# A change to a kernel

A Trainium2 kernel in Tile. Each change is traced through the code before it is run; then its result is given, and at the end why.

## The inputs

From the reference program:

~~~python
D_MODEL = 1024
BATCH = 1
SEQ = 1024
DEPTH = 1
DEC_BATCH = 8
DEC_SEQ = 8
PAST_LEN = 8192
PAGE_SIZE = 128
MIX_WIDTH = D_MODEL
W_A = MIX_WIDTH // 4
W_B = MIX_WIDTH // 4
W_C = MIX_WIDTH // 4
W_D = MIX_WIDTH - W_A - W_B - W_C
CONV_W = 4
RG_HEADS = 4
RG_HD = W_A // RG_HEADS
RG_C = 8.0
SSD_HEAD_DIM = 64
SSD_HEADS = W_B // SSD_HEAD_DIM
SSD_GROUPS = 2
SSD_STATE = 64
SSD_CHUNK = 64
SSD_BC = SSD_GROUPS * SSD_STATE
SSD_CONV_CH = W_B + 2 * SSD_BC
GDN_HEAD_DIM = 64
GDN_HEADS = W_C // GDN_HEAD_DIM
GDN_CHUNK = 64
GDN_CONV_CH = 3 * W_C
S5_GROUP = 16
S5_GROUPS = W_D // S5_GROUP
S5_STATE = 64
ALPHA = (2.0 * DEPTH) ** 0.25
BETA_OUT = (8.0 * DEPTH) ** -0.25
IN_SPLITS = (W_A, W_A,
             SSD_CONV_CH, SSD_HEADS, W_B,
             GDN_CONV_CH, GDN_HEADS, GDN_HEADS, W_C,
             W_D, W_D)
IN_COLS = sum(IN_SPLITS)
kernel_name = "hybrid_rglru_ssd_gdn_s5_step"
F32 = jnp.float32
_first_inputs = setup_inputs
_narrow_inputs = setup_inputs
~~~

The reference program's inputs, by name, type and shape:

~~~text
x_prompt: float32 [1, 1024, 1024]
x_sample: float32 [8, 8, 1024]
cache_rglru_conv: float32 [1, 8, 3, 256]
state_rglru: float32 [1, 8, 256]
cache_ssd_conv: float32 [1, 8, 3, 512]
state_ssd: float32 [1, 8, 4, 64, 64]
cache_gdn_conv: float32 [1, 8, 3, 768]
state_gdn: float32 [1, 8, 4, 64, 64]
state_s5_re: float32 [1, 8, 16, 64]
state_s5_im: float32 [1, 8, 16, 64]
w_in: float32 [1, 1024, 2828]
w_out: float32 [1, 1024, 1024]
ln_g: float32 [1, 1024]
ln_b: float32 [1, 1024]
rg_conv_w: float32 [1, 4, 256]
rg_conv_b: float32 [1, 256]
rg_gate_a_w: float32 [1, 4, 64, 64]
rg_gate_a_b: float32 [1, 256]
rg_gate_x_w: float32 [1, 4, 64, 64]
rg_gate_x_b: float32 [1, 256]
rg_lambda: float32 [1, 256]
ssd_conv_w: float32 [1, 4, 512]
ssd_conv_b: float32 [1, 512]
ssd_dt_bias: float32 [1, 4]
ssd_a_log: float32 [1, 4]
ssd_d: float32 [1, 4]
ssd_norm_w: float32 [1, 256]
gdn_conv_w: float32 [1, 4, 768]
gdn_conv_b: float32 [1, 768]
gdn_dt_bias: float32 [1, 4]
gdn_a_log: float32 [1, 4]
gdn_norm_w: float32 [1, 64]
s5_lambda_re: float32 [1, 16, 64]
s5_lambda_im: float32 [1, 16, 64]
s5_log_dt: float32 [1, 16]
s5_b_re: float32 [1, 16, 64, 16]
s5_b_im: float32 [1, 16, 64, 16]
s5_c_re: float32 [1, 16, 16, 64]
s5_c_im: float32 [1, 16, 16, 64]
s5_d: float32 [1, 256]
s5_glu_w: float32 [1, 256, 256]
s5_glu_b: float32 [1, 256]
~~~

## The kernel

This version passes the check below. Parts that the changes do not touch are left out, as marked.

~~~python
import math
from contextlib import ExitStack
import concourse.bass as bass
import concourse.tile as tile
from concourse import mybir
from concourse._compat import with_exitstack
F32 = mybir.dt.float32
F32R = mybir.dt.float32r
F16 = mybir.dt.float16
BF = mybir.dt.bfloat16
I32 = mybir.dt.int32
AF = mybir.ActivationFunctionType
OP = mybir.AluOpType
AX = mybir.AxisListType.X
PS = bass.MemoryType.PSUM
DR = bass.MemoryType.DRAM
P = 128
NP = 1024
NS = 64
T = NP + NS
CL = NP + 88
SW = CL + 3
NB = 8
ALPHA = 2.0 ** 0.25
BLOCKS = ((0, 320), (320, 704), (704, 1088))
C_AX, C_AG, C_XBC, C_DT, C_BG, C_QKV, C_BD, C_CG, C_DU, C_DG = (
    0, 256, 512, 1024, 1028, 1284, 2052, 2060, 2316, 2572)
def seqs(ap):
    return ap.rearrange("p (b e) -> p b e", e=11)
def toks(ap):
    return ap.rearrange("p (b e) -> p b e", e=8)
@with_exitstack
def hybrid_step(ctx, tc, I, O, dbg=None):
# ... lines 34 to 37 left out
    V = nc.vector
    G = nc.gpsimd
    tt, ts, stt = V.tensor_tensor, V.tensor_scalar, V.scalar_tensor_tensor
    I = {k: v[0] if k not in ("x_prompt", "x_sample") else v for k, v in I.items()}
    con = ctx.enter_context(tc.tile_pool(name="con", bufs=1))
    xp = ctx.enter_context(tc.tile_pool(name="xp", bufs=1))
    wp = ctx.enter_context(tc.tile_pool(name="wp", bufs=4))
    sm = ctx.enter_context(tc.tile_pool(name="sm", bufs=8))
    bp = ctx.enter_context(tc.tile_pool(name="bp", bufs=2))
    cs = ctx.enter_context(tc.tile_pool(name="cs", bufs=6))
    cc = ctx.enter_context(tc.tile_pool(name="cc", bufs=2))
    dp_ = tc.tile_pool(name="dp", bufs=11, reuse_waits="tile")
    dp = dp_.__enter__()
    pg = ctx.enter_context(tc.tile_pool(name="pg", bufs=2, space=PS))
    pm = ctx.enter_context(tc.tile_pool(name="pm", bufs=3, space=PS))
    dr = ctx.enter_context(tc.tile_pool(name="dr", bufs=1, space=DR))
    uid = [0]
    def nm(s):
        uid[0] += 1
        return f"{s}_{uid[0]}"
    def const(shape, dt=F32, name="c"):
        n = nm(name)
        return con.tile(shape, dt, name=n, tag=n)
    def early(shape, dt=F32, name="c"):
        n = nm(name)
        return dp.tile(shape, dt, name=n, tag=n, bufs=1)
    def strip(pool, dt=F32, name="s"):
        return pool.tile([P, SW], dt, name=nm(name), tag="s")
    def tmp(name="t", dt=F32):
        return bp.tile([P, 256], dt, name=nm(name), tag="t")
    def small(shape, dt=F32, name="m"):
        n = 4 * math.prod(shape[1:])
        return sm.tile(shape, dt, name=nm(name), tag="m%d" % n, bufs={144: 5, 72: 1, 64: 4, 48: 2}.get(n, 8))
    banks = {"b": 2, "i": 3, "s": 1}
    turn = [0]
    def bank(name="p", tag="b"):
        if tag == "e":
            tag = "bisibi"[turn[0] % 6]
            turn[0] += 1
        return pm.tile([P, 512], F32, name=nm(name), tag=tag, bufs=banks[tag])
    def run(g):
        for _ in g:
            pass
    def merge(*streams):
        live = [[g, 0.0, w] for g, w in streams]
        while live:
            e = min(live, key=lambda e: e[1] / e[2])
            try:
                c = next(e[0])
                e[1] += c
                yield c
            except StopIteration:
                live.remove(e)
    def dump(name, ap):
        if dbg is not None and name in dbg:
            nc.sync.dma_start(dbg[name], ap)
    def bc(ap, n):
        return ap.unsqueeze(2).to_broadcast([ap.shape[0], ap.shape[1], n])
    def row(a):
        return a.rearrange("(o d) -> o d", o=1)
    xs2 = I["x_sample"].rearrange("b j d -> (b j) d")
    xp2 = I["x_prompt"][0]
    def load_x(i, x):
        n = NS if i == 0 else P
        nc.sync.dma_start(x[:n, :1024], xs2 if i == 0 else xp2[P * (i - 1):P * i])
        return x, n
    w_in = I["w_in"].rearrange("(k p) e -> p k e", p=P)
    lo_eng = [V]
    def load_w(parts, kn=4, pool=None):
        n = sum(b - a for a, b in parts)
        his, los = [], []
        if pool is not None:
            kp = 8 if 8 * n <= SW else 4
            big = [[strip(pool, F32R, name=nm_)[:, :kp * n].rearrange("p (k n) -> p k n", k=kp) for _ in range(8 // kp)] for nm_ in ("wh", "wl")]
        for k0 in range(0, 8, kn):
            wr = wp.tile([P, 536], F32, name=nm("wr"), tag="wr", bufs=2)
# ... lines 114 to 118 left out
            if pool is None:
                hv_, lv = (wp.tile([P, 536], F32R, name=nm(t), tag=t)[:, :kn * n].rearrange("p (k n) -> p k n", k=kn) for t in ("wh", "wl"))
# ... lines 121 to 139 left out
    def add_rows(key, src, n, w):
        rows[key] = at[0]
        G.dma_start(prm[at[0]:at[0] + n, :w], src)
        at[0] += n
# ... lines 144 to 162 left out
    xh = xp.tile([P, 8, T], F32R, name="xh", tag="xh")
    xl = xp.tile([P, 8, T], F32R, name="xl", tag="xl")
    def x_tile(i):
        x, n = load_x(i, strip(cs, name="x"))
        c0 = 0 if i == 0 else NS + P * (i - 1)
        for q in range(2):
            px = bank("px", "e")
            pv = px.rearrange("p (k t) -> p k t", k=4)
            for k in range(4):
                kk = 4 * q + k
                tr(pv[:, k, :n], x[:n, kk * P:(kk + 1) * P], idf[:n, :n])
            act(xh[:, 4 * q:4 * q + 4, c0:c0 + n], pv[:, :, :n], AF.Copy)
            tt(xl[:, 4 * q:4 * q + 4, c0:c0 + n], pv[:, :, :n], xh[:, 4 * q:4 * q + 4, c0:c0 + n].bitcast(F32), OP.subtract)
    pcol = const([P, off[6]], F32, "pcol")
    def columns():
        pps = bank("pps", "e")
        for t in range(6):
            tr(pps[:, off[t]:off[t + 1]], prm[:nrow[t], t * P:(t + 1) * P], idf[:nrow[t], :nrow[t]])
        V.tensor_copy(pcol, pps[:, :off[6]])
        for t0, r0, r1_ in ((0, 0, 5), (2, 0, 5), (4, 0, 5), (0, n768, n768 + 5), (2, n768, n768 + 5), (0, n512, nhalf)):
            z = pcol[:, off[t0]:off[t0 + 2]].rearrange("p (t r) -> p t r", t=2)[:, :, r0:r1_]
            ts(z, z, 0.5, None, op0=OP.mult)
        act(nega, hv[:, 8:16], AF.Exp)
        ts(nega, nega, -1.0, None, op0=OP.mult)
    nega = const([P, 8], F32, "nega")
    tiles_of = {"gdn_conv_w": 6, "ssd_conv_w": 4, "rg_conv_w": 2}
    def col(key, i):
        j, t = divmod(i, tiles_of.get(key, 6))
        c = off[t] + rows[key] + j
        return pcol[:, c:c + 1]
    def cached(key, i):
        c = off[i] + rows[key]
        return pcol[:, c:c + 24].rearrange("p (b e) -> p b e", e=3)
    def gemm_block(w, a, b, evac):
        whi, wlo = w
        ps = pg.tile([P, 512], F32, name=nm("pg"), tag="g")
        o = ps[:, :b - a]
        for k in range(8):
            mm(o, whi[k], xh[:, k, a:b], start=(k == 0), stop=False)
            mm(o, whi[k], xl[:, k, a:b], start=False, stop=False)
            mm(o, wlo[k], xh[:, k, a:b], start=False, stop=(k == 7))
        evac(a, b, o)
    def gemm_ch(c0, evac):
        w = load_w([(c0, c0 + P)])
        for a, b in BLOCKS:
            gemm_block(w, a, b, evac)
            yield 3.7
    flip = [0]
    def copy_out(dst, src):
        flip[0] += 1
        if flip[0] % 4:
            act(dst, src, AF.Copy)
        else:
            V.tensor_copy(dst, src)
    def gemm_strip(c0, key, i, pool):
        s = strip(pool, name="z")
        G.memset(s[:, 0:3], 0.0)
        G.tensor_copy(seqs(s[:, 1027:SW])[:, :, 0:3], cached(key, i))
        def evac(a, b, o):
            if a == 0:
                copy_out(seqs(s[:, 1027:SW])[:, :, 3:11], toks(o[:, :NS]))
                copy_out(s[:, 3:3 + b - NS], o[:, NS:])
            else:
                copy_out(s[:, 3 + a - NS:3 + b - NS], o)
        yield from gemm_ch(c0 + P * i, evac)
        return s
    def conv(s, wkey, bkey, i, nt):
        acc = strip(cc, name="acc")
        act(acc[:, :CL], s[:, :CL], AF.Identity, bias=col(bkey, i), scale=col(wkey, i))
        for j in range(1, 4):
            stt(acc[:, :CL], s[:, j:j + CL], col(wkey, j * nt + i), acc[:, :CL], OP.mult, OP.add)
        return acc
    def keep_tail(s, dst):
        G.tensor_copy(dst[:, 0:3], s[:, 1024:1027])
        G.tensor_copy(dst[:, 3:27].rearrange("p (b e) -> p b e", e=3), seqs(s[:, 1027:SW])[:, :, 8:11])
    def silu_compact(s, acc):
        a0, s0 = seqs(acc[:, NP:CL])[:, :, 3:11], toks(s[:, 0:NS])
        act(s0, a0, AF.Tanh)
        act(s[:, NS:T], acc[:, :NP], AF.Tanh)
        stt(s0, s0, 1.0, a0, OP.add, OP.mult)
        stt(s[:, NS:T], s[:, NS:T], 1.0, acc[:, :NP], OP.add, OP.mult)
    def new_tails():
        return tmp("tails")[:, :162].rearrange("p (t e) -> p t e", e=27)
    def store_tails(gt, nt, oi):
        t = 0
        while t < nt:
            n = min(2, nt - t)
            pt = bank("pt")
            for j in range(n):
                tr(pt[:27, j * P:(j + 1) * P], gt[:, t + j], idf)
            o = tmp("tl")
            copy_out(o[:27, :n * P], pt[:27, :n * P])
            nc.sync.dma_start(O[oi][0, 0, :, t * P:(t + n) * P], o[0:3, :n * P])
            nc.sync.dma_start(O[oi + 8][0].rearrange("b r c -> (b r) c")[:, t * P:(t + n) * P], o[3:27, :n * P])
            t += n
# ... lines 258 to 295 left out
    def rsqrt_fine(o, x, n):
        b = small([P, n], name="b")
        V.tensor_copy(b, x.bitcast(I32))
        ts(b, b, -0.5, 1597463007.0, op0=OP.mult, op1=OP.add)
        y = small([P, n], I32, name="y")
        V.tensor_copy(y, b)
        y = y.bitcast(F32)
        for i in range(4):
            tt(b, y, y, OP.mult)
            tt(b, b, x, OP.mult)
            ts(b, b, -0.5, 1.5, op0=OP.mult, op1=OP.add)
            tt(o if i == 3 else y, y, b, OP.mult)
    ud_d = [dr.tile([P, 8, 136], F32, name=f"dud{i}", tag=f"dud{i}") for i in range(2)]
    def load_s5():
        for i, key in enumerate(("ssd_dt_bias", "gdn_dt_bias", "ssd_a_log", "gdn_a_log", "ssd_d")):
            nc.sync.dma_start(hv[:, 4 * i:4 * i + 4], row(I[key]).to_broadcast([P, 4]))
        for j, key in enumerate(("s5_lambda_re", "s5_lambda_im")):
            nc.sync.dma_start(s5in[:8, j * P:(j + 1) * P], I[key].rearrange("(q g) n -> q (g n)", g=2))
        nc.sync.dma_start(s5in[:8, 256:258], I["s5_log_dt"].rearrange("(q g) -> q g", g=2))
        for j, key in enumerate(("s5_c_re", "s5_c_im")):
            for g in range(2):
                nc.sync.dma_start(s5in[:, 258 + j * P + g * 64:258 + j * P + g * 64 + 64], I[key].rearrange("(q g) i n -> g q i n", g=2)[g])
        nc.sync.dma_start(s5in[:, 514:770], row(I["s5_d"]).to_broadcast([P, 256]))
        for j, key in enumerate(("state_s5_re", "state_s5_im")):
            nc.sync.dma_start(s5in[:64, 770 + j * P:770 + (j + 1) * P], I[key].rearrange("b (q g) n -> (b q) (g n)", g=2))
    def u_tiles():
# ... lines 322 to 334 left out
        for i in range(2):
            nc.sync.dma_start(ud_d[i], us[i])
            U = strip(dp, name="U")[:, :T].rearrange("p (g c) -> p g c", g=8)
# ... lines 338 to 341 left out
    bg_d = dr.tile([9, P, 256], F32, name="bgd", tag="bgd")
    def gemm_tok():
        whi, wlo = load_w([(C_DT, C_DT + 260), (C_BD, C_BD + 8)], 2, cs)
        for i in range(9):
            c0 = 0 if i == 0 else NS + P * (i - 1)
            ps = pg.tile([P, 512], F32, name=nm("pg"), tag="g")
            o = ps[:, :268]
            for k in range(8):
                mm(o, xh[:, k, c0:c0 + P], whi[k], start=(k == 0), stop=False)
                mm(o, xl[:, k, c0:c0 + P], whi[k], start=False, stop=False)
                mm(o, xh[:, k, c0:c0 + P], wlo[k], start=False, stop=(k == 7))
            z = strip(cs, name="bg")
            t, g = z[:, :268], z[:, 268:524]
            act(t, o, AF.Copy)
# ... lines 356 to 360 left out
    def decays(x, bias, na):
        xb = small([P, 9, 4], name="xb")
        tt(xb, x, bias.rearrange("p (o h) -> p o h", o=1).to_broadcast([P, 9, 4]), OP.add)
        d = softplus(xb.rearrange("p a b -> p (a b)"), 36)
        dt = const([P, 9, 4], F32, "dt")
        V.tensor_copy(dt.rearrange("p a b -> p (a b)"), d)
        da = small([P, 9, 4], name="da")
        tt(da, dt, na.rearrange("p (o h) -> p o h", o=1).to_broadcast([P, 9, 4]), OP.mult)
        daf = da.rearrange("p a b -> p (a b)")
        ps = bank("ac")
        mm(ps[:, 4:36], tri, daf[:, 4:36], start=True, stop=True)
        mm(ps[:, 0:4], tris, daf[:, 0:4], start=True, stop=True)
        mm(ps[:, 44:76], ones, daf[:, 4:36], start=True, stop=True)
        mm(ps[:, 40:44], seqm, daf[:, 0:4], start=True, stop=True)
        ac = const([P, 9, 4], F32, "ac")
        acf = ac.rearrange("p a b -> p (a b)")
        V.tensor_copy(acf, ps[:, 0:36])
        nac = const([P, 9, 4], F32, "nac")
        nacf = nac.rearrange("p a b -> p (a b)")
        ts(nacf, acf, -1.0, None, op0=OP.mult)
        ea = const([P, 9, 4], F32, "ea")
        act(ea, ac, AF.Exp)
        el = const([P, 9, 4], F32, "el")
        act(el.rearrange("p a b -> p (a b)"), ps[:, 40:76], AF.Exp)
        ed = const([P, 9, 4], F32, "ed")
        tt(ed.rearrange("p a b -> p (a b)"), ps[:, 40:76], nacf, OP.add)
        act(ed, ed, AF.Exp)
        return dt, ac, nac, ea, el, ed
    def chunk_cols(ti):
        return (0, NS) if ti == 0 else (NS + P * (ti - 1), P)
    magic = 1.5 * 2.0 ** 23
    yd_d = [dr.tile([P, 8, 136], F32, name=f"ydd{i}", tag=f"ydd{i}") for i in range(2)]
    zd_d = [dr.tile([P, T], F32, name=f"zdd{i}", tag=f"zdd{i}") for i in range(2)]
    def s5(dp):
        def dk(name):
            return dp.tile([P, 512], F32, name=nm(name), tag="k", bufs=4)
        def dt_(name):
            return dp.tile([P, 512], F32, name=nm(name), tag="w", bufs=4)
        def cmul(o, a, b, sh, e0=V, e1=V, conj=False):
            n = math.prod(sh)
            d = {1: "p (a) -> p a", 2: "p (a b) -> p a b", 3: "p (a b c) -> p a b c"}[len(sh)]
            kw = dict(zip("abc", sh))
            for j, (u, v, op) in enumerate((((a[0], b[0]), (a[1], b[1]), OP.add if conj else OP.subtract),
                                            ((a[0], b[1]), (a[1], b[0]), OP.subtract if conj else OP.add))):
                x, y = (dt_("cm")[:, :n].rearrange(d, **kw) for _ in range(2))
                e0.tensor_tensor(x, *u, OP.mult)
                e1.tensor_tensor(y, *v, OP.mult)
                e0.tensor_tensor(o[j], x, y, op)
# ... lines 409 to 462 left out
        def pr2(t, a, b):
            return t[:, 0, a:b], t[:, 1, a:b]
# ... lines 465 to 492 left out
        u4 = small([P, 2, 8], name="u4")
        cmul((u4[:, 0], u4[:, 1]), (u2[:, 0], u2[:, 1]), (u2[:, 0], u2[:, 1]), [8])
        u8 = early([P, 2, 8], F32, "u8")
        cmul((u8[:, 0], u8[:, 1]), (u4[:, 0], u4[:, 1]), (u4[:, 0], u4[:, 1]), [8])
        sq = small([P, 2, 8], name="sq")
        tt(sq, u8, u8, OP.mult)
        nr = small([P, 8], name="nr")
        tt(nr, sq[:, 0], sq[:, 1], OP.add)
        ts(nr, nr, -0.5, 1.5, op0=OP.mult, op1=OP.add)
        for j in range(2):
            tt(u8[:, j], u8[:, j], nr, OP.mult)
        ck = dk("ck")
        ctr = ck[:, 0:384].rearrange("p (r m) -> p r m", r=3)
        pc = bank("s5c", "e")
        for j in range(2):
            tr(pc[:, j * P:(j + 1) * P], s5in[:, 258 + j * P:258 + (j + 1) * P], idf)
        V.tensor_copy(ctr[:, 0:2], pc[:, :256].rearrange("p (a b) -> p a b", a=2))
        ts(ctr[:, 2], pc[:, P:256], -1.0, None, op0=OP.mult)
        drow = s5in[:, 514:770]
        kk = dk("kk")
        kst, dm = kk[:, :256], kk[:, 256:]
        G.affine_select(dm.rearrange("p (g i) -> p g i", i=16), drow.rearrange("p (g i) -> p g i", i=16), pattern=[[0, 16], [1, 16]],
                        compare_op=OP.is_equal, fill=0.0, base=112, channel_multiplier=-1)
        kv = kst.rearrange("p (q g i) -> p q g i", q=8, g=2)
        dv = dm.rearrange("p (q g i) -> p q g i", q=8, g=2)
        hin = early([P, 2, 64], F32, "hin")
        ph = bank("hin", "e")
        for j, key in enumerate(("state_s5_re", "state_s5_im")):
            tr(ph[:, j * 64:(j + 1) * 64], s5in[:64, 770 + j * P:770 + (j + 1) * P], idf[:64, :64])
        V.tensor_copy(hin, ph[:, :P].rearrange("p (a b) -> p a b", a=2))
        sf = early([P, 2, 72], F32, "sf")
        cd = dk("cd").rearrange("p (r q g i) -> p r q g i", r=2, q=8, g=2)
        G.memset(cd, 0.0)
        for r_ in range(2):
            for g in range(2):
                sl = slice(g * 64, (g + 1) * 64)
                G.tensor_copy(cd[sl, r_, :, g], ctr[sl, 2 * r_].rearrange("p (q i) -> p q i", i=16))
        def sums(hf):
            q0 = 4 * hf
            ab = strip(dp, name="ab")[:, :1024].rearrange("p (r q s j) -> p r q s j", r=2, q=4, s=8)
            pe = [pwr[:, r_, q0:q0 + 4].unsqueeze(3).to_broadcast([P, 4, 8, 16]) for r_ in range(2)]
            be = [bb[:, r_, q0:q0 + 4].unsqueeze(2).to_broadcast([P, 4, 8, 16]) for r_ in range(2)]
            cmul((ab[:, 0], ab[:, 1]), pe, be, [4, 8, 16])
            abf = ab.rearrange("p r q s j -> p r q (s j)")
            lg = strip(dp, name="lg")[:, :1024].rearrange("p (r q m) -> p r q m", r=2, q=4)
            for r_ in range(2):
                pl = bank("lg", "e")
                for q in range(4):
                    tr(pl[:, q * P:(q + 1) * P], abf[:, r_, q], idf)
                act(lg[:, r_].rearrange("p q m -> p (q m)"), pl, AF.Copy)
            pkk = bank("kst", "e")[:, :P].rearrange("p (q m) -> p q m", q=4)
            for q in range(4):
                for r_ in range(2):
                    mm(pkk[:, q], abf[:, r_, q], cd[:, r_, q0 + q].rearrange("p g i -> p (g i)"), start=(r_ == 0), stop=(r_ == 1))
            tt(kv[:, q0:q0 + 4].rearrange("p q g i -> p q (g i)"), pkk, dv[:, q0:q0 + 4].rearrange("p q g i -> p q (g i)"), OP.add)
            return lg
        def lags(hf):
            tz = strip(dp, name="tz")[:, :1024].rearrange("p (g t i) -> p g t i", g=8, t=8)
            for tp in range(2):
                pt = bank("tz", "e")
                for j in range(4):
                    t = 4 * tp + j
                    mm(pt[:, j * P:(j + 1) * P], wid[:, 16 * (7 - t):16 * (7 - t) + P], kst[:, hf * P:(hf + 1) * P], start=True, stop=True)
                act(tz[:, :, 4 * tp:4 * tp + 4], pt.rearrange("p (t g i) -> p g t i", t=4, g=8), AF.Copy)
            return tz
        def outs(hf):
            q0 = 4 * hf
            lo = strip(dp, name="lo")[:, :1024].rearrange("p (r q t i) -> p r q t i", r=2, q=4, t=8)
            pa = [pwa[:, r_, q0:q0 + 4].unsqueeze(3).to_broadcast([P, 4, 8, 16]) for r_ in range(2)]
            ce = [ctr[:, r_].rearrange("p (q i) -> p q i", i=16)[:, q0:q0 + 4].unsqueeze(2).to_broadcast([P, 4, 8, 16]) for r_ in range(3)]
            n = [4, 8, 16]
            for j, (u, v) in enumerate((((pa[0], ce[0]), (pa[1], ce[1])), ((pa[0], ce[2]), (pa[1], ce[0])))):
                x, y = (dt_("cm").rearrange("p (a b c) -> p a b c", a=4, b=8) for _ in range(2))
                G.tensor_tensor(x, *u, OP.mult)
                G.tensor_tensor(y, *v, OP.mult)
                G.tensor_tensor(lo[:, j], x, y, OP.subtract)
            return lo.rearrange("p r q t i -> p r q (t i)")
        def table(hf):
            q0 = 4 * hf
            tab = strip(dp, name="tab")[:, :1024].rearrange("p (r q c) -> p r q c", r=2, q=4)
            for j in range(2):
                (V if hf == 0 else G).tensor_copy(tab[:, j, :, 0], u8[:, j, q0:q0 + 4])
            s = 1
            while s < P:
                cmul(tuple(tab[:, j, :, s:2 * s] for j in range(2)), tuple(tab[:, j, :, 0:s] for j in range(2)),
                     tuple(tab[:, j, :, s - 1:s].to_broadcast([P, 4, s]) for j in range(2)), [4, s], *((V, V) if hf == 0 else (G, G)))
                s *= 2
            return tab[:, 0], tab[:, 1]
        def half_run(hf, U, lg, lo, tz, tab):
            q0 = 4 * hf
            g_ = strip(dp, name="G")[:, :T].rearrange("p (r q c) -> p r q c", r=2, q=4)
            for q in range(4):
                pv = bank("G", "e")[:, :272].rearrange("p (r c) -> p r c", r=2)
                for r_ in range(2):
                    for g in range(2):
                        mm(pv[g * 64:(g + 1) * 64, r_], lg[:, r_, q, g * 64:(g + 1) * 64], U[:, 2 * q + g], start=True, stop=True)
                act(g_[:, :, q], pv, AF.Copy)
            gp = g_[:, :, :, 8:]
            gd = strip(dp, name="gd")[:, :1024].rearrange("p (r q c) -> p r q c", r=2, q=4)
            cmul((gd[:, 0], gd[:, 1]), tab, (gp[:, 0], gp[:, 1]), [4, P], V, V, conj=True)
            for q in range(4):
                for r_ in range(2):
                    V.tensor_tensor_scan(gd[:, r_, q], mag8[:, q0 + q:q0 + q + 1].to_broadcast([P, P]), gd[:, r_, q], 0.0, OP.mult, OP.add)
            H = strip(dp, name="H")[:, :1096].rearrange("p (r q c) -> p r q c", r=2, q=4)
            V.memset(H[:, :, :, 8:9], 0.0)
            for r_ in range(2):
                V.tensor_copy(H[:, r_, :, 0:8], hin[:, r_].rearrange("p (b q) -> p q b", q=8)[:, q0:q0 + 4])
            cmul((H[:, 0, :, 9:], H[:, 1, :, 9:]), tab, (gd[:, 0], gd[:, 1]), [4, P], V, V)
            for r_ in range(2):
                V.tensor_copy(sf[:, r_, 64 + q0:64 + q0 + 4], H[:, r_, :, 136])
            a8 = tuple(bc(pw[:, r_, 8, q0:q0 + 4], 8) for r_ in range(2))
            hs = dt_("hs")[:, :64].rearrange("p (r q b) -> p r q b", r=2, q=4)
            cmul((hs[:, 0], hs[:, 1]), a8, (H[:, 0, :, 0:8], H[:, 1, :, 0:8]), [4, 8])
            for r_ in range(2):
                tt(sf[:, r_, 0:64].rearrange("p (b q) -> p q b", q=8)[:, q0:q0 + 4], hs[:, r_], g_[:, r_, :, 0:8], OP.add)
            ys = strip(dp, name="ys")[:, :T].rearrange("p (g c) -> p g c", g=8)
            tzf = tz.rearrange("p g t i -> p g (t i)")
            ysv = ys.rearrange("p (q g) c -> p g q c", g=2)
            for q in range(0, 4, 2):
                pv = [bank("y", "e")[:, :272].rearrange("p (q c) -> p q c", q=2) for _ in range(2)]
                for j in range(2):
                    for g2 in range(2):
                        mm(pv[g2][:, j], tzf[:, 2 * (q + j) + g2], U[:, 2 * (q + j) + g2], start=True, stop=False)
                    for r_ in range(2):
                        for g2 in range(2):
                            sl = slice(g2 * 64, (g2 + 1) * 64)
                            mm(pv[g2][:, j], lo[sl, r_, q + j], H[sl, r_, q + j, 0:136], start=False, stop=(r_ == 1))
                for g2 in range(2):
                    act(ysv[:, g2, q:q + 2], pv[g2], AF.Gelu)
            nc.sync.dma_start(yd_d[hf], ys)
            yt = strip(dp, name="yt")[:, :T].rearrange("p (t c) -> p t c", t=8)
            for g in range(8):
                nc.sync.dma_start(yt[g * 16:(g + 1) * 16], yd_d[hf][:, g].rearrange("(t i) c -> i t c", i=16))
            return yt.rearrange("p t c -> p (t c)")
        yield
        U0, U1 = U_
        lg0 = sums(0)
        lg1 = sums(1)
        tab0 = table(0)
        tz0 = lags(0)
        lo0 = outs(0)
        y0 = half_run(0, U0, lg0, lo0, tz0, tab0)
        tab1 = table(1)
        tz1 = lags(1)
        lo1 = outs(1)
        y1 = half_run(1, U1, lg1, lo1, tz1, tab1)
        pt = bank("sf", "e")
        for r_ in range(2):
            tr(pt[:72, r_ * P:(r_ + 1) * P], sf[:, r_], idf)
        o = tmp("sfo")
        V.tensor_copy(o[:72], pt[:72, :256])
        for r_ in range(2):
            nc.sync.dma_start(O[16 + r_][0].rearrange("b (q g) n -> (b q) (g n)", g=2), o[:64, r_ * P:(r_ + 1) * P])
            nc.sync.dma_start(O[8 + r_][0, 0].rearrange("(q g) n -> q (g n)", g=2), o[64:72, r_ * P:(r_ + 1) * P])
        yield
        glu = strip(dp, name="glu")[:, :512].rearrange("p (k f) -> p k f", k=2)
        nc.sync.dma_start(glu, I["s5_glu_w"].rearrange("(k p) f -> p k f", p=P))
        yts = (y0, y1)
        for f in range(2):
            s = strip(dp, name="sg")
            for a, b in BLOCKS:
                pb = bank("glu", "e")
                for k in range(2):
                    mm(pb[:, :b - a], glu[:, k, f * P:(f + 1) * P], yts[k][:, a:b], start=(k == 0), stop=(k == 1))
                act(s[:, a:b], pb[:, :b - a], AF.Tanh, bias=col("s5_glu_b", f), scale=0.5)
            stt(s[:, :T], s[:, :T], 1.0, yts[f], OP.add, OP.mult)
            nc.sync.dma_start(zd_d[f], s[:, :T])
    def gammas(wk, ti, ac, nac, heads, ptag, stag, bufs):
        n = NS if ti == 0 else P
        pr_ = bank("gam", ptag)
        pv = pr_[:n, :4 * n].rearrange("p (h t) -> p h t", h=4)
        neg = negs if ti == 0 else negp
        mm(pv, idb[:n, :n], neg.unsqueeze(1).to_broadcast([n, 4, n]), start=True, stop=False)
        for j, h in enumerate(heads):
            mm(pv[:, j], ac[:n, ti, h:h + 1].to_broadcast([n, n]), idf[:n, :n], start=False, stop=(j == 3), is_transpose=True)
        g = wk.tile([P, 4, P], F32, name=nm("gam"), tag=stag, bufs=bufs)
        for j, h in enumerate(heads):
            act(g[:n, j, :n], pv[:, j], AF.Exp, bias=nac[:n, ti, h:h + 1])
        return g
    def h4(z):
        return z.rearrange("p (h d) -> p h d", h=4)
    HO = (0, 2, 1, 3)
    def norms(tiles):
        ps = bank("ssq")
        pv = ps[:, :36].rearrange("p (c h) -> p c h", h=4)
        for hp, s in enumerate(tiles):
            z = strip(cc, name="sq")
            act(z[:, :T], s[:, :T], AF.Square)
            for ti in range(9):
                c0, n = chunk_cols(ti)
                mm(pv[:, ti, 2 * hp:2 * hp + 2], z[:, c0:c0 + P], half, start=True, stop=True)
        w = small([P, 36], name="ssq")
        ts(w, ps[:, :36], eps6, None, op0=OP.add)
        r = const([P, 9, 4], F32, "rn")
        rsqrt_fine(r.rearrange("p a b -> p (a b)"), w, 36)
        return r
    def gdn(wk, up, q, k, v, rk, rq):
        def r1(name, tag="r", bufs=3):
            return wk.tile([P, 256], F32, name=nm(name), tag=tag, bufs=bufs)
        def f16(name, tag, n, bufs):
            return wk.tile([P, n], F16, name=nm(name), tag=tag, bufs=bufs)
        dt, ac, nac, ea, el, ed = dec_c
        beta = const([P, 9, 4], F32, "beta")
        act(beta, raw[:, :, 4:8], AF.Tanh, scale=0.5)
        ts(beta, beta, 0.5, 0.5, op0=OP.mult, op1=OP.add)
        nea = const([P, 9, 4], F32, "nea")
        ts(nea, ea, -1.0, None, op0=OP.mult)
        rq2 = const([P, 9, 4], F32, "rq2")
        tt(rq2, rq, rq, OP.mult)
        ts(rq2, rq2, 1.0 / 4096, None, op0=OP.mult)
        rq8 = const([P, 9, 4], F32, "rq8")
        ts(rq8, rq, 0.125, None, op0=OP.mult)
        ah, al, tb, yb = (wk.tile([P, 4, P], F16, name=t, tag=t) for t in ("ah", "al", "tb", "yb"))
        for t in (ah, al, tb, yb):
            G.memset(t, 0.0)
        S = const([P, 2, P], F32, "S")
        V.memset(S, 0.0)
        def prep(ti):
            c0, n = chunk_cols(ti)
            c = slice(c0, c0 + n)
            pk = bank("kt", "i")
            for hp in range(2):
                tr(pk[:n, hp * P:(hp + 1) * P], k[hp][:, c], idf)
            for hp in range(2):
                tr(pk[:n, (2 + hp) * P:(3 + hp) * P], v[hp][:, c], idf)
            kh = r1("kh", "kh", 1)
            vt = r1("vt", "vk", 3)
            act(vt[:n], pk[:n, 256:], AF.Copy)
            tt(h4(kh[:n]), h4(pk[:n, :256]), bc(rk[:n, ti], 64), OP.mult)
            yield 0.4
            kd = r1("kd", "vk", 3)
            G.tensor_tensor(h4(kd[:n]), h4(kh[:n]), bc(ed[:n, ti], 64), OP.mult)
            gam = gammas(wk, ti, ac, nac, HO, "i", "g", 2)
            yield 0.6
            pT = bank("khT", "i")
            for hp in range(2):
                tr(pT[:, hp * n:(hp + 1) * n], kh[:n, hp * P:(hp + 1) * P], idf[:n, :n])
            for hp in range(2):
                copy_out(k[hp][:, c], pT[:, hp * n:(hp + 1) * n])
            yield 0.2
            A = wk.tile([P, 4, P], F32, name=nm("A"), tag="g", bufs=2)
            Pm = wk.tile([P, 4, P], F32, name=nm("Pm"), tag="py", bufs=3)
            pb = [bank("kq", "i")[:n, :4 * n].rearrange("p (y z t) -> p y z t", y=2, z=2) for _ in range(2)]
            for y, rhs in enumerate((k, q)):
                for hp in range(2):
                    for hh in range(2):
                        sl = slice(hh * 64, hh * 64 + 64)
                        mm(pb[hh][:, y, hp], k[hp][sl, c], rhs[hp][sl, c], start=True, stop=True)
            yield 1.7
            for hh in range(2):
                for hp in range(2):
                    h = 2 * hp + hh
                    stt(A[:n, 2 * hh + hp, :n], pb[hh][:, 0, hp], beta[:n, ti, h:h + 1], gam[:n, 2 * hh + hp, :n], OP.mult, OP.mult)
                tt(Pm[:n, 2 * hh:2 * hh + 2, :n], pb[hh][:, 1], gam[:n, 2 * hh:2 * hh + 2, :n], OP.mult)
            G.affine_select(A[:n, :, :n], A[:n, :, :n], pattern=[[0, 4], [1, n]], compare_op=OP.not_equal, fill=1.0, base=0, channel_multiplier=-1)
            yield 0.1
            return dict(ti=ti, n=n, c=c, vt=vt, kd=kd, A=A, P=Pm)
        def invert(d):
            n, A = d["n"], d["A"]
            nb = n // 64
            lo, hi = slice(0, 64), slice(64, P)
# ... lines 754 to 759 left out
            def pk(z):
                return z.rearrange("p (h t) -> p h t", h=4)
            def spread(dst, src):
                for s in blocks:
                    V.tensor_copy(dst[s, :, s], src[s])
# ... lines 765 to 767 left out
            X = Y = None
            for l in range(3 if n == NS else 6):
# ... lines 770 to 779 left out
                XY = f16("XY", "XY", 512, 2)
# ... lines 781 to 785 left out
                X, Y = pk(XY[:, :256]), pk(XY[:, 256:])
# ... lines 787 to 799 left out
            Yf = wk.tile([P, 4, P], F32, name=nm("Yf"), tag="py", bufs=3)
# ... lines 801 to 820 left out
        def state(d):
# ... lines 822 to 824 left out
            R = vt
            if not first:
                if ti == 0:
                    KS = [h4(bank("ks", t)[:n, :256]) for t in "sb"]
# ... lines 829 to 834 left out
                    sqm = wk.tile([P, 4, P], F32, name=nm("sqm"), tag="g", bufs=2).rearrange("p h t -> p (h t)").rearrange("p (b e j) -> p b e j", b=8, e=8)
# ... lines 836 to 838 left out
                    for hp in range(2):
                        for y, src in enumerate((k, q)):
                            msk = wk.tile([P, 4, P], F32, name=nm("mk"), tag="g", bufs=2).rearrange("p h t -> p (h t)").rearrange("p (b t) -> p b t", b=8)
# ... lines 842 to 854 left out
                R = r1("R")
# ... lines 856 to 864 left out
            W = r1("W")
            tt(h4(W)[:n], h4(pw_[:n, :256]), bc(beta[:n, ti], 64), OP.mult)
            yield 0.8
            if ti == 0:
                for hp in range(2):
# ... lines 870 to 876 left out
                    for hh in range(2):
                        h = 2 * hp + hh
                        wm = wk.tile([P, 4, P], F32, name=nm("wm"), tag="g", bufs=2).rearrange("p h t -> p (h t)").rearrange("p (b v) -> p b v", b=8)
# ... lines 880 to 927 left out
        def make(ti):
            ds[ti] = yield from prep(ti)
            yield from invert(ds[ti])
        def tail(ti):
            st = state(ds[ti])
            yield next(st)
            if ti:
                yield from finish(ds[ti - 1])
            yield from st
        seq = tuple(range(9))
        yield from make(0)
        for ti, nx in zip(seq, seq[1:] + (None,)):
            if nx is None:
                yield from tail(ti)
                yield from finish(ds[ti])
            else:
                yield from merge((tail(ti), 3.5), (make(nx), 9.0))
        po = tmp("Sout")[:, :P].rearrange("p (z v) -> p z v", z=2)
        for hh in range(2):
# ... lines 947 to 949 left out
    def ssd(wk, up, x, BT, CT):
        def r1(name):
            return wk.tile([P, 256], F32, name=nm(name), tag="b1", bufs=5)
        def g2(name):
            return wk.tile([P, 4, P], F32, name=nm(name), tag="b2", bufs=2)
# ... lines 955 to 963 left out
        def chunk(ti):
# ... lines 965 to 981 left out
            if last:
                yield from finish(*last.pop())
            pcb = [bank("cb0"), bank("cb1")]
            for g in range(2):
                sl = slice(g * 64, g * 64 + 64)
                mm(pcb[g][:n, :n], BT[sl, c], CT[sl, c], start=True, stop=True)
            M = g2("M")
# ... lines 989 to 1074 left out
                pe = bank("els")
                mm(pe[:, 0:8], e, sel0, start=True, stop=True)
                els = small([P, 8], name="els")
                V.tensor_copy(els, pe[:, 0:8])
                bm = g2("bm").rearrange("p h t -> p (h t)").rearrange("p (b n) -> p b n", b=8)
                tt(bm[:NS], bt[:NS, g * 64:g * 64 + 64].unsqueeze(1).to_broadcast([NS, 8, 64]), bc(selq, 64), OP.mult)
                ps = bank("hs")
                mm(ps, xw[:NS, g * P:(g + 1) * P], bm[:NS].rearrange("p b n -> p (b n)"), start=True, stop=True)
                G.tensor_tensor(st[:, g], st[:, g], bc(els, 64), OP.mult)
                tt(st[:, g], st[:, g], ps.rearrange("p (b n) -> p b n", b=8), OP.add)
                nc.sync.dma_start(O[13][0].rearrange("b (g hh) p n -> g (hh p) b n", hh=2)[g], st[:, g])
        for ti in range(9):
            yield from chunk(ti)
        yield from finish(*last.pop())
        pt = bank("hT")
        tr(pt[:, :P], Hs.rearrange("p h d -> p (h d)"), idf)
        o = tmp("ho")
        V.tensor_copy(o[:, :P], pt[:, :P])
        for g in range(2):
            nc.sync.dma_start(O[5][0, 0].rearrange("(g hh) p n -> g (hh p) n", hh=2)[g], o[:, g * 64:(g + 1) * 64])
    def rglru(wk, up, xc, out):
        gw = wk.tile([P, 4, P], F32, name=nm("gw"), tag="b2", bufs=2).rearrange("p (j i) m -> p j i m", j=2)
        G.memset(gw, 0.0)
        for j, key in enumerate(("rg_gate_a_w", "rg_gate_x_w")):
            for i in range(2):
                for hh in range(2):
                    sl = slice(hh * 64, hh * 64 + 64)
                    nc.sync.dma_start(gw[sl, j, i, sl], I[key][2 * i + hh])
        nl = small([P, 2], name="nl")
        ts(nl, pcol[:, rows["rg_lambda"]:rows["rg_lambda"] + off[1] + 1:off[1]], -1.0, None, op0=OP.mult)
        spl = softplus(nl, 2)
        c4 = const([P, 2, 2], F32, "c4")
        ts(c4[:, 0], spl, -4.0, None, op0=OP.mult)
        ts(c4[:, 1], spl, 4.0, None, op0=OP.mult)
        hf = small([P, 2, 9], name="hfin")
        for i in range(2):
            r, g = strip(up, name="r"), strip(up, name="gi")
            for j, dst in enumerate((r, g)):
                for a in range(0, CL, 384):
                    b = min(CL, a + 384)
                    pb = bank("rg")
                    mm(pb[:, :b - a], gw[:, j, i], xc[i][:, a:b], start=True, stop=True)
                    act(dst[:, a:b], pb[:, :b - a], AF.Tanh, bias=col(("rg_gate_a_b", "rg_gate_x_b")[j], i), scale=0.5)
                yield 2.0
            stt(g[:, :CL], g[:, :CL], 1.0, xc[i][:, :CL], OP.add, OP.mult)
            a_ = xc[i]
            act(a_[:, :CL], r[:, :CL], AF.Exp, scale=c4[:, 0, i:i + 1], bias=c4[:, 0, i:i + 1])
            act(r[:, :CL], r[:, :CL], AF.Tanh, scale=c4[:, 1, i:i + 1], bias=c4[:, 1, i:i + 1])
            q = strip(up, name="aq")
            G.tensor_tensor(q[:, :CL], a_[:, :CL], a_[:, :CL], OP.mult)
            stt(r[:, :CL], q[:, :CL], 1.0, r[:, :CL], OP.add, OP.mult)
            act(r[:, :CL], r[:, :CL], AF.Sqrt, scale=0.25)
            tt(g[:, :CL], g[:, :CL], r[:, :CL], OP.mult)
            G.memset(seqs(a_[:, NP:CL])[:, :, 2], 0.0)
            G.tensor_copy(seqs(g[:, NP:CL])[:, :, 2], pcol[:, off[i] + rows["state_rglru"]:off[i] + rows["state_rglru"] + 8])
            V.tensor_tensor_scan(q[:, :CL], a_[:, :CL], g[:, :CL], 0.0, OP.mult, OP.add)
            G.tensor_copy(hf[:, i, 0:1], q[:, NP - 1:NP])
            G.tensor_copy(hf[:, i, 1:9], seqs(q[:, NP:CL])[:, :, 10])
            out.append(q)
            yield 0.1
        pt = bank("hf")
        for i in range(2):
            tr(pt[:9, i * P:(i + 1) * P], hf[:, i], idf)
        o = tmp("hfo")
        V.tensor_copy(o[:9], pt[:9, :256])
        nc.sync.dma_start(O[3][0], o[0:1])
        nc.sync.dma_start(O[11][0], o[1:9])
    U_ = []
    u_run, s5_run = u_tiles(), s5(dp)
    next(u_run)
    next(s5_run)
    run(u_run)
    gemm_tok()
    tri = early([P, P], F32, "tri")
    ts(tri, it, 0, None, op0=OP.is_ge)
    idh = const([P, P], F16, "idh")
    V.tensor_copy(idh, idf)
    idb = const([P, P], BF, "idb")
    V.tensor_copy(idb, idf)
    idp = const([P, 64], F16, "idp")
    for b in range(2):
        V.tensor_copy(idp[b * 64:(b + 1) * 64], idf[b * 64:(b + 1) * 64, b * 64:(b + 1) * 64])
    ones = early([P, P], F32, "ones")
    V.memset(ones, 1.0)
    seqm = early([P, P], F32, "seqm")
    sv = seqm.rearrange("p (b j) -> p b j", j=8)
    ov = ones.rearrange("p (b j) -> p b j", j=8)
    G.affine_select(sv, ov, pattern=[[-8, 16], [0, 8]], compare_op=OP.is_ge, fill=0.0, base=0, channel_multiplier=1)
    G.affine_select(sv, sv, pattern=[[8, 16], [0, 8]], compare_op=OP.is_ge, fill=0.0, base=7, channel_multiplier=-1)
    tris = early([P, P], F32, "tris")
    tt(tris, tri, seqm, OP.mult)
    negp = const([P, P], BF, "negp")
    negs = const([NS, NS], BF, "negs")
    ts(negp, tri, -1.0, 1e30, op0=OP.add, op1=OP.mult)
    ts(negs, tris[:NS, :NS], -1.0, 1e30, op0=OP.add, op1=OP.mult)
    lev = const([P, 6, 64], BF, "lev")
    G.memset(lev, 0.0)
    for l in range(6):
        m = 1 << l
        nb = 64 // (2 * m)
        for b in range(2):
            v = lev[b * 64:(b + 1) * 64, l].rearrange("p (b h i) -> p b h i", h=2, i=m)[:, :, 0]
            G.memset(v, -1.0)
            G.affine_select(v, v, pattern=[[-2 * m, nb], [0, m]], compare_op=OP.is_ge, fill=0.0, base=-m, channel_multiplier=1)
            G.affine_select(v, v, pattern=[[2 * m, nb], [0, m]], compare_op=OP.is_ge, fill=0.0, base=2 * m - 1, channel_multiplier=-1)
    half = const([P, 2], F32, "half")
    V.memset(half, 0.0)
    V.memset(half[:64, 0:1], 1.0)
    V.memset(half[64:, 1:2], 1.0)
    selq = const([NS, NB], F32, "selq")
    V.tensor_copy(selq, seqm[:NS, 0:NS:8])
    sel0 = const([NS, NB], F32, "sel0")
    V.tensor_copy(sel0, idf[:NS, 0:NS:8])
    mexp = const([P, 4], F32, "mexp")
    V.memset(mexp, -0.5)
    next(s5_run)
    columns()
    run(s5_run)
    dec_c = decays(raw[:, :, 8:12], hv[:, 4:8], nega[:, 4:8])
    dec_b = decays(raw[:, :, 0:4], hv[:, 0:4], nega[:, 0:4])
    dp_.__exit__(None, None, None)
    def conv_of(s, wkey, bkey, i, nt, tails, silu=True):
        acc = conv(s, wkey, bkey, i, nt)
        keep_tail(s, tails[:, i])
        if silu:
            silu_compact(s, acc)
        return s if silu else acc
    def conv_in(c0, key, wkey, bkey, i, nt, pool, tails, silu=True):
        s = yield from gemm_strip(c0, key, i, pool)
        return conv_of(s, wkey, bkey, i, nt, tails, silu)
    tails = new_tails()
    z, rn = {}, []
    def in_c():
        for i in (2, 3, 0, 1, 4, 5):
            z[i] = yield from conv_in(C_QKV, "cache_gdn_conv", "gdn_conv_w", "gdn_conv_b", i, 6, cs, tails)
            if i in (1, 3):
                rn.append(norms((z[i - 1], z[i])))
        store_tails(tails, 6, 6)
    run(in_c())
    q, k, v = (z[0], z[1]), (z[2], z[3]), (z[4], z[5])
    up = ctx.enter_context(tc.tile_pool(name="up", bufs=8, reuse_waits="tile"))
    wk = ctx.enter_context(tc.tile_pool(name="wk", bufs=1, reuse_waits="tile"))
    done = set()
    mix = [None] * 8
    def gate(c0, pool):
        g = strip(pool, name="gate")
        def evac(a, b, o):
            act(g[:, a:b], o, AF.Tanh, scale=0.5)
            stt(g[:, a:b], g[:, a:b], 1.0, o, OP.add, OP.mult)
        yield from gemm_ch(c0, evac)
        return g
    def side():
        lo_eng[0] = V
        bw_ = tc.tile_pool(name="bw", bufs=1, reuse_waits="tile")
        bw = bw_.__enter__()
        tails, xc, zb = new_tails(), [], []
        for i in range(2):
            xc.append((yield from conv_in(C_AX, "cache_rglru_conv", "rg_conv_w", "rg_conv_b", i, 2, up, tails, silu=False)))
        store_tails(tails, 2, 2)
        def ahead():
            for i in range(4):
                zb.append((yield from gemm_strip(C_XBC, "cache_ssd_conv", i, up)))
        hA = []
        yield from merge((rglru(bw, up, xc, hA), 30.0), (ahead(), 44.0))
        for i in range(2):
            g = yield from gate(C_AG + P * i, up)
            stt(toks(g[:, :NS]), toks(g[:, :NS]), 0.5, seqs(hA[i][:, NP:CL])[:, :, 3:11], OP.mult, OP.mult)
            stt(g[:, NS:T], g[:, NS:T], 0.5, hA[i][:, :NP], OP.mult, OP.mult)
            mix[i] = g
        tails = new_tails()
        for i in range(4):
            conv_of(zb[i], "ssd_conv_w", "ssd_conv_b", i, 4, tails)
            yield 0.0
        store_tails(tails, 4, 4)
        yield from merge((ssd(bw, up, zb[0:2], zb[2], zb[3]), 40.0), (gates_cd(), 44.0))
        mix[2:4] = zb[0:2]
        bw_.__exit__(None, None, None)
        yield from project()
    gc = [None] * 2
    def gates_cd():
        for i in range(2):
            g = yield from gate(C_DG + P * i, up)
            y = strip(cc, name="yD")
            nc.sync.dma_start(y[:, :T], zd_d[i])
            gv = g[:, :T].rearrange("p (c t) -> p c t", t=8)
            stt(gv, gv, 0.25, y[:, :T].rearrange("p (t c) -> p c t", t=8), OP.mult, OP.mult)
            mix[6 + i] = g
        for i in range(2):
            gc[i] = yield from gate(C_CG + P * i, cc)
    def project():
        xq = ctx.enter_context(tc.tile_pool(name="xq", bufs=2, reuse_waits="tile"))
        woh = xp.tile([P, 8, 1024], F32R, name="woh", tag="xh")
        wol = xp.tile([P, 8, 1024], F32R, name="wol", tag="xl")
        w_out = I["w_out"].rearrange("(k p) e -> p k e", p=P)
        def w_half(e):
            for k_ in range(8):
                tag = ("wr", "wh", "wl", "wr", "wh", "wl", "wh", "wl")[k_]
                wr = wp.tile([P, 536], F32, name=nm("wo"), tag=tag, bufs=2 if tag == "wr" else 4)[:, :512]
                nc.sync.dma_start(wr, w_out[:, k_, e])
                act(woh[:, k_, e], wr, AF.Copy)
                tt(wol[:, k_, e], wr, woh[:, k_, e].bitcast(F32), OP.subtract)
        w_half(slice(0, 512))
        lnp = []
        for key in ("ln_g", "ln_b"):
            t = strip(up, name="ln")[:, :1024]
            nc.sync.dma_start(t, row(I[key]).to_broadcast([P, 1024]))
            lnp.append(t)
        for i in range(9):
            c0, n = chunk_cols(i)
            c = slice(c0, c0 + n)
            y = xq.tile([P, 1024], F32, name=nm("y"), tag="y")
            load_x(i, y)
            while i not in done:
                yield 0.5
            for j in range(2):
                stt(v[j][:, c], v[j][:, c], 1.0, gc[j][:, c], OP.mult, OP.mult)
            mh, ml = [], []
            for k0 in (0, 4):
                h_, l_ = (wp.tile([P, 536], F32R, name=nm(t), tag=t)[:, :4 * n].rearrange("p (k n) -> p k n", k=4) for t in ("wh", "wl"))
                for k_ in range(4):
                    m = (v[k0 + k_ - 4] if k0 + k_ in (4, 5) else mix[k0 + k_])[:, c]
                    act(h_[:, k_], m, AF.Copy)
                    tt(l_[:, k_], m, h_[:, k_].bitcast(F32), OP.subtract)
                    mh.append(h_[:, k_])
                    ml.append(l_[:, k_])
            if i == 0:
                w_half(slice(512, 1024))
            st = small([P, 2, 6], name="bn")
            for hf in range(2):
                ps = pg.tile([P, 512], F32, name=nm("pg"), tag="g")
                e = slice(hf * 512, hf * 512 + 512)
                for k_ in range(8):
                    mm(ps[:n], mh[k_], woh[:, k_, e], start=(k_ == 0), stop=False)
                    mm(ps[:n], mh[k_], wol[:, k_, e], start=False, stop=False)
                    mm(ps[:n], ml[k_], woh[:, k_, e], start=False, stop=(k_ == 7))
                stt(y[:n, e], y[:n, e], ALPHA, ps[:n], OP.mult, OP.add)
                V.bn_stats(st[:n, hf], y[:n, e])
                yield 5.2
            mv = small([P, 2], name="mv")
            V.bn_aggr(mv[:n], st[:n])
            v1 = small([P, 1], name="v1")
            ts(v1[:n], mv[:n, 1:2], 1e-5, None, op0=OP.add)
            rs = small([P, 1], name="rs")
            G.tensor_tensor(rs[:n], v1[:n], mexp[:n, 0:1], OP.pow)
            dst = O[1].rearrange("b j d -> (b j) d") if i == 0 else O[0][0, P * (i - 1):P * i]
            if i < 8:
                nb = small([P, 1], name="nb")
                stt(nb[:n], mv[:n, 0:1], -1.0, rs[:n], OP.mult, OP.mult)
                act(y[:n], y[:n], AF.Identity, bias=nb[:n], scale=rs[:n])
                G.tensor_tensor(y[:n], y[:n], lnp[0][:n], OP.mult)
                G.tensor_tensor(y[:n], y[:n], lnp[1][:n], OP.add)
                nc.sync.dma_start(dst, y[:n])
            else:
                for e in (slice(0, 512), slice(512, 1024)):
                    stt(y[:, e], y[:, e], mv[:, 0:1], lnp[0][:, e], OP.subtract, OP.mult)
                for e in (slice(0, 512), slice(512, 1024)):
                    stt(y[:, e], y[:, e], rs, lnp[1][:, e], OP.mult, OP.add)
                    nc.sync.dma_start(dst[:, e], y[:, e])
    run(merge((gdn(wk, up, q, k, v, *rn), 130.0), (side(), 280.0)))
_INS = ['x_prompt', 'x_sample', 'cache_rglru_conv', 'state_rglru', 'cache_ssd_conv', 'state_ssd', 'cache_gdn_conv',
        'state_gdn', 'state_s5_re', 'state_s5_im', 'w_in', 'w_out', 'ln_g', 'ln_b', 'rg_conv_w', 'rg_conv_b',
        'rg_gate_a_w', 'rg_gate_a_b', 'rg_gate_x_w', 'rg_gate_x_b', 'rg_lambda', 'ssd_conv_w', 'ssd_conv_b',
        'ssd_dt_bias', 'ssd_a_log', 'ssd_d', 'ssd_norm_w', 'gdn_conv_w', 'gdn_conv_b', 'gdn_dt_bias', 'gdn_a_log',
        'gdn_norm_w', 's5_lambda_re', 's5_lambda_im', 's5_log_dt', 's5_b_re', 's5_b_im', 's5_c_re', 's5_c_im',
        's5_d', 's5_glu_w', 's5_glu_b']
def _states(n):
    return [(1, n, 3, 256), (1, n, 256), (1, n, 3, 512), (1, n, 4, 64, 64), (1, n, 3, 768), (1, n, 4, 64, 64), (1, n, 16, 64), (1, n, 16, 64)]
_OUTS = [(1, 1024, 1024), (8, 8, 1024)] + _states(1) + _states(8)
def kernel(**inputs):
    import numpy as _np
    import concourse.bacc as _bacc
    from concourse.bass_utils import run_bass_kernel_spmd as _run
    nc = _bacc.Bacc("TRN2", target_bir_lowering=False, num_devices=1)
    arrays, ins, outs = {}, {}, []
    for name in _INS:
        a = _np.ascontiguousarray(inputs[name])
        arrays[f"in_{name}_dram"] = a
        ins[name] = nc.dram_tensor(f"in_{name}_dram", a.shape, mybir.dt.from_np(a.dtype), kind="ExternalInput").ap()
    for i, shape in enumerate(_OUTS):
        outs.append(nc.dram_tensor(f"out_{i}_dram", shape, F32, kind="ExternalOutput").ap())
# ... lines 1355 to 1359 left out
~~~

## The check

Each version is built for the chip and then run in the instruction-level simulator with its race detector on. The run must end, and the outputs must be finite and agree with the reference within bounds. A version can fail by a data race, a semaphore race, a deadlock, NaN or inf, wrong values, a read of memory that it has not written, or a refusal by the build. The simulator fills memory that was never written with NaN and refuses most reads of bytes that still belong to an earlier tile. Tile gives a tile its slot at its first write; tiles of one tag take their slots in the order in which the code first writes them, while other ready work may be reordered; a deadlock over slots is found when the kernel is built. The race detector takes semaphore waits and drains, with what follows from them, as order. Queue order serves between TensorE's matmuls and transposes, except in the row-tile case below; on another engine it does not order a compute instruction's write after an earlier compute instruction's read, whatever the distance. It also counts as data races, when nothing orders them, two engines on one PSUM bank and 32-partition quadrant, reads included; two matmuls from different row tiles of one tiling mode into one bank and quadrant; and two Pool instructions in which different Q7 cores both read or both write the same 16 partitions, the cores being counted from each operand's start partition. A wait on an engine's compute instruction covers its earlier compute instructions. Most reads of SBUF or PSUM bytes last written under another tensor's name are refused, padding included.

## Change 1, to the kernel above

~~~diff
--- before.py
+++ after.py
@@ -605,6 +605,7 @@
             cmul((hs[:, 0], hs[:, 1]), a8, (H[:, 0, :, 0:8], H[:, 1, :, 0:8]), [4, 8])
             for r_ in range(2):
                 tt(sf[:, r_, 0:64].rearrange("p (b q) -> p q b", q=8)[:, q0:q0 + 4], hs[:, r_], g_[:, r_, :, 0:8], OP.add)
+            yield
             ys = strip(dp, name="ys")[:, :T].rearrange("p (g c) -> p g c", g=8)
             tzf = tz.rearrange("p g t i -> p g (t i)")
             ysv = ys.rearrange("p (q g) c -> p g q c", g=2)
@@ -631,11 +632,11 @@
         tab0 = table(0)
         tz0 = lags(0)
         lo0 = outs(0)
-        y0 = half_run(0, U0, lg0, lo0, tz0, tab0)
+        y0 = yield from half_run(0, U0, lg0, lo0, tz0, tab0)
         tab1 = table(1)
         tz1 = lags(1)
         lo1 = outs(1)
-        y1 = half_run(1, U1, lg1, lo1, tz1, tab1)
+        y1 = yield from half_run(1, U1, lg1, lo1, tz1, tab1)
         pt = bank("sf", "e")
         for r_ in range(2):
             tr(pt[:72, r_ * P:(r_ + 1) * P], sf[:, r_], idf)
@@ -1187,8 +1188,17 @@
     V.tensor_copy(sel0, idf[:NS, 0:NS:8])
     mexp = const([P, 4], F32, "mexp")
     V.memset(mexp, -0.5)
+    z, early_z = {}, (2, 3, 0, 1, 4, 5)
+    def strip_c(i):
+        z[i] = yield from gemm_strip(C_QKV, "cache_gdn_conv", i, cs)
     next(s5_run)
     columns()
+    for i in early_z[:2]:
+        run(strip_c(i))
+    next(s5_run)
+    for i in early_z[2:3]:
+        run(strip_c(i))
+    next(s5_run)
     run(s5_run)
     dec_c = decays(raw[:, :, 8:12], hv[:, 4:8], nega[:, 4:8])
     dec_b = decays(raw[:, :, 0:4], hv[:, 0:4], nega[:, 0:4])
@@ -1203,10 +1213,12 @@
         s = yield from gemm_strip(c0, key, i, pool)
         return conv_of(s, wkey, bkey, i, nt, tails, silu)
     tails = new_tails()
-    z, rn = {}, []
+    rn = []
     def in_c():
         for i in (2, 3, 0, 1, 4, 5):
-            z[i] = yield from conv_in(C_QKV, "cache_gdn_conv", "gdn_conv_w", "gdn_conv_b", i, 6, cs, tails)
+            if i not in z:
+                yield from strip_c(i)
+            conv_of(z[i], "gdn_conv_w", "gdn_conv_b", i, 6, tails)
             if i in (1, 3):
                 rn.append(norms((z[i - 1], z[i])))
         store_tails(tails, 6, 6)
~~~

### Trace

1. The diff, hunk by hunk.
- Hunk 1: a `yield` in `half_run` between the `sf` adds and `ys = strip(dp, name="ys")`; `half_run` becomes a generator. No buffer changes.
- Hunk 2: both calls become `yield from half_run(...)`; `s5` gains two stops.
- Hunk 3: `z`, `early_z` and `strip_c` are defined. The GEMM strips 2, 3 and 0 are traced between pieces of `s5`. Touched: `cs` tag "s" (6 slots), `wp` tags "wr" (2), "wh" and "wl" (4 each), `pg` tag "g" (2 banks), `pcol`, `xh`, `xl`, the counter `flip`.
- Hunk 4: `in_c` skips the GEMM for an index already in `z` and calls `conv_of` directly.

2. Where does each `next(s5_run)` stop? The printed stops of `s5` were one `yield` before `U0, U1 = U_` and one before `glu`. The new ones lie between them.
- First `next`, before `run(u_run)`: unless lines 409 to 492 hold a further `yield`, it stops before `U0, U1 = U_`. It cannot pass that line, since `U_` is not yet filled.
- Second `next`: the old stop was after the `sf` stores, before the GLU part that reads `col("s5_glu_b", f)`. The new stop is inside `half_run(0)`, after `sums`, `table(0)`, `lags(0)`, `outs(0)` and the scans.
- Then `columns()`, strip 2, strip 3.
- Third `next`: the `y` matmuls of half 0, then `table(1)`, `lags(1)`, `outs(1)`, up to the stop in `half_run(1)`.
- Strip 0.
- Fourth `next`: rest of half 1, `sf` stores, stop before `glu`. `run(s5_run)` finishes.
An extra unprinted `yield` would shift all stops one earlier; no `next` then reaches the end either, so no `StopIteration` escapes. `return yt.rearrange(...)` still reaches `y0` and `y1` through `yield from`.

3. Is `pcol` written before its new readers? `gemm_strip` reads `cached(key, i)`, a slice of `pcol`. `columns()` holds `V.tensor_copy(pcol, pps[:, :off[6]])` and the 0.5 scalings, and is traced before `run(strip_c(2))`. The GLU reader stays after it too. `xh` and `xl` were already read whole by `gemm_tok()`, earlier still. Every moved read has its writer ahead of it.

4. Does the earlier `columns()` disturb the "e" rotation? `"bisibi"[turn[0] % 6]` has period 6, with slots b 2, i 3, s 1. `bank("pps", "e")` now takes its turn between the four "G" banks and the four "y" banks of half 0, so the "e" banks from there up to and including `sf` move by one tag. At the stop no PSUM tile is open: each `pv` of "G" has been read by `act(g_[:, :, q], pv, AF.Copy)`. The only place with two "e" tiles live is `pv = [bank("y", "e") ... for _ in range(2)]`. Neighbouring letters are b-i, i-s, s-i, i-b, b-i, i-b: always different tags, so always two tiles. The row-tile matmuls `lo[sl, ...]` with `g2` 0 and 1 write `pv[0]` and `pv[1]`, separate live tiles in separate banks, whatever the turn. The Trainium skill, PSUM — Partial Sum Buffer, warns of different row tiles in one bank; the pairing keeps them apart. `pps` is read only by VectorE.

5. Do the slots of `cs` suffice? Users in trace order: the `x` strips, the four weight strips of `gemm_tok` (n = 268, 8·268 = 2144 > SW = 1115, so kp = 4, two each for "wh" and "wl"), nine `bg` strips, then z2, z3, z0, z1, z4, z5. All earlier users are traced inside or before `gemm_tok()`. The tail of `gemm_tok` is left out; `raw` and `bg_d` hold what outlives it. `t`, `g` and `z` are locals there, so later code cannot read those strips. Their release depends on nothing after them. Six z strips live at once fill six slots, as before. `s5` and `decays` take no `cs` strip, so holding three during `s5` blocks nobody.

6. Can slot waits form a cycle? z2 waits for a `gemm_tok` strip to be released. `load_w([(c0, c0 + P)])` with kn = 4 runs two trips: two "wr", two "wh", two "wl". Strip 2 takes two "wh" slots of four, strip 3 the other two; strip 0 waits for the 72 matmuls of strip 2 (3 blocks × 24). Those need `pg` banks, freed by `copy_out` into z2, which needs only z2's slot. Each `run(strip_c(i))` is traced whole, so every release depends on instructions traced earlier than the allocation that waits. In `dp` tag "s" the order of first writes is unchanged, and no `s5` tile waits on a result of the hoisted strips. The body of `load_w` is partly left out. No cycle follows from the printed lines.

7. Is the name `z` overwritten? `columns` assigns `z` as its own local, as do `gemm_tok` and `norms`. `strip_c` only assigns an item, so it uses the enclosing dict. The old `z, rn = {}, []` is cut to `rn = []`, so the three entries survive. `in_c`: i = 2, 3, 0 are found; i = 1, 4, 5 run `strip_c`. `conv_of` with `silu=True` returns `s`, the strip itself, so `z[i]` names the same tile as before. `norms` runs on (z2, z3), then (z0, z1); `rn` keeps the order rk, rq.

8. Does `flip` change results? If no printed `s5` or `decays` code calls `copy_out`, and none does, the order of calls stays strip 2, 3, 0, 1, 4, 5. Each strip makes four calls: two for block (0, 320), one each for the others. In block 0 the two readers share one bank; should one fall to VectorE and one to ScalarE, Tile serializes two engines on one bank of a tile. The assignment is the old one, and both are fp32 copies.

9. New neighbours on GpSimd. `G.memset(s[:, 0:3], 0.0)` and the `G.tensor_copy` into `s[:, 1027:SW]` start at partition 0, as does their source `pcol`. They follow the `outs(0)` products and precede `table(1)` and `outs(1)`, all with 128 partitions from 0, so each Q7 core keeps its own 16. Offset Pool work such as the `cd[sl, ...]` copies touches `cd` and `ctr`, not z or `pcol`, so it shares no bytes with them, which does not by itself rule out two Q7 cores on the same 16 partitions; z's slot is reached only through the release of a `gemm_tok` strip.

10. New neighbours on VectorE and ScalarE. The evacuations read PSUM and write z; no added instruction has two SBUF inputs from different quadrants. ScalarE now mixes Copy and the Exp for `nega` with Gelu, which costs table loads only. `nega` is still written before `decays`.

11. Space. No tile or tag is added. `cs`, `wp` and `pg` are opened beside `dp` already; PSUM stays 2 + 2 + 3 + 1 = 8 banks. Nothing is removed.

12. Weighing. The change reorders whole, self-contained GEMM strips and adds no arithmetic. The riskiest new access is the early read `cached(key, i)` of `pcol`, closed by `columns()` standing before the first `run(strip_c(i))`; next is the early claim of three `cs` slots, closed by the count in step 5. What remains is a slot deadlock or reuse race from the scheduler or from unprinted lines, possible but not shown. The forecast is a pass.

Verdict before the run: it passes the check (chance of passing: 80 in 100).

### Result

The version passed the check.

## Why change 1 passed

A near version read memory that it had not written, or went out of bounds:

~~~text
RuntimeError: Attempt to read data for sbuf tensor pcol_7_117 (id: 14) accessed memory that's uninitialized
~~~

From that version to this one:

~~~diff
--- before.py
+++ after.py
@@ -1193,11 +1193,11 @@
         z[i] = yield from gemm_strip(C_QKV, "cache_gdn_conv", i, cs)
     next(s5_run)
-    for i in early_z[:0]:
+    columns()
+    for i in early_z[:2]:
         run(strip_c(i))
     next(s5_run)
-    for i in early_z[0:2]:
+    for i in early_z[2:3]:
         run(strip_c(i))
     next(s5_run)
-    columns()
     run(s5_run)
     dec_c = decays(raw[:, :, 8:12], hv[:, 4:8], nega[:, 4:8])
~~~

The change hoists three `gemm_strip` calls into the middle of `s5`. Each, right after `G.memset(s[:, 0:3], 0.0)`, issues `G.tensor_copy(seqs(s[:, 1027:SW])[:, :, 0:3], cached(key, i))`, and `cached` returns a slice of `pcol`. The tile is first written by `V.tensor_copy(pcol, pps[:, :off[6]])` inside `columns()`.

The deciding rule comes from the code and the message: Tile draws dependencies in trace order, so a read traced before the first write of its tile has no writer to wait on, and the simulator refuses most such reads, as it did this one.

This version calls `columns()` right after the `next(s5_run)` that precedes the strips, before `run(strip_c(i))` for `early_z[:2]`, so strips 2, 3 and 0 all follow the write. In the near version `early_z[:0]` was empty, `early_z[0:2]` ran strips 2 and 3, and `columns()` came only after the last `next(s5_run)`. The message names the tensor, `pcol_7_117`, but not the instruction; the reader is likely that GpSimd copy for strip 2, the first printed read of `pcol` in trace order. The other printed readers, apart from the same copy for strip 3, such as `col("s5_glu_b", f)` under `run(s5_run)`, followed `columns()` in both versions.

On a chip (not run) the near version would likely have copied stale or unsynchronised bytes into the cached conv columns.

The trace in hindsight. Step 3 decided it: `columns()` is traced before `run(strip_c(2))`, exactly the order that the near version lost. Step 9 is false in one clause: only the GpSimd writes of strips 2 and 3 precede `table(1)` and `outs(1)`; those of strip 0 are traced after them, as step 2 itself lists. Its conclusion stands, since all these operands start at partition 0.

Steps 2, 5 and 6 rested partly on left-out lines (the stops in the unprinted part of `s5`, the tail of `gemm_tok`, the body of `load_w`); step 3 took the writing of `xh` and `xl` from the earlier reads in `gemm_tok()`. The pass settles, for the build and the simulator, the doubts left in step 12: no slot deadlock over `cs`, `wp` or `pg`, and no reuse race reported. It settles nothing about the chip.

To carry over. When a stage is hoisted between the `next()` calls of a generator, list every tile that it reads, helpers such as `cached` included, and check that the call which first writes each tile is traced before the stage's new position.
